# A change to a kernel

A Trainium2 kernel in raw Bass. Each change is traced through the code before it is run; then its result is given, and at the end why.

## The inputs

From the reference program:

~~~python
D_MODEL = 1024
BATCH = 1
SEQ = 2048
DEPTH = 1
CTX_LEN = 256
GRID_W = 64
D_MIX = D_MODEL
CHUNK = 128
EPS = 1e-6
RET_HEADS = 4
RET_WIDTH = D_MIX // 2
RET_DK = RET_WIDTH // RET_HEADS
RET_DV = RET_WIDTH // RET_HEADS
ROPE_BASE = 10000.0
SSD_WIDTH = D_MIX - RET_WIDTH
SSD_HEADDIM = 64
SSD_HEADS = SSD_WIDTH // SSD_HEADDIM
SSD_GROUPS = 2
SSD_HPG = SSD_HEADS // SSD_GROUPS
SSD_STATE = 128
SSD_CONV = 5
SSD_CONV_CH = SSD_WIDTH + 2 * SSD_GROUPS * SSD_STATE
D_PROJ = 4 * RET_WIDTH + SSD_WIDTH + SSD_CONV_CH + 2 * SSD_HEADS
MOE_GROUPS = 4
EXPERTS_PER_GROUP = 8
N_EXPERTS = MOE_GROUPS * EXPERTS_PER_GROUP
TOP_K = 2
D_EXPERT = D_MODEL // 2
MOE_BLOCK = 128
kernel_name = "hybrid_retention_ssd_hmoe_prefix_dit"
~~~

The reference program's inputs, by name, type and shape:

~~~text
x: float32 [1, 2048, 1024]
c: float32 [1, 1024]
ctx: float32 [1, 256, 1024]
c_ctx: float32 [1024]
w_mod: float32 [1, 1024, 6144]
b_mod: float32 [1, 6144]
norm_pre_mix: float32 [1, 1024]
norm_post_mix: float32 [1, 1024]
norm_pre_ffn: float32 [1, 1024]
norm_post_ffn: float32 [1, 1024]
w_in: float32 [1, 1024, 3600]
w_out: float32 [1, 1024, 1024]
ret_decay_f: float32 [1, 4]
ret_decay_b: float32 [1, 4]
ret_gn_w: float32 [1, 512]
ssd_conv_w: float32 [1, 5, 1024]
ssd_conv_b: float32 [1, 1024]
ssd_dt_bias_f: float32 [1, 8]
ssd_dt_bias_b: float32 [1, 8]
ssd_a_log_f: float32 [1, 8]
ssd_a_log_b: float32 [1, 8]
ssd_d: float32 [1, 8]
ssd_norm_w: float32 [1, 512]
moe_w_rg: float32 [1, 1024, 4]
moe_b_rg: float32 [1, 4]
moe_w_re: float32 [1, 4, 1024, 8]
moe_b_re: float32 [1, 4, 8]
moe_w_gate: float32 [1, 32, 1024, 512]
moe_w_up: float32 [1, 32, 1024, 512]
moe_w_down: float32 [1, 32, 512, 1024]
~~~

## The kernel

This version passes the check below. Parts that the changes do not touch are left out, as marked.

~~~python
from contextlib import ExitStack
import numpy as np
import concourse.bass as bass
from concourse import mybir
F32 = mybir.dt.float32
I32 = mybir.dt.int32
F32R = mybir.dt.float32r
U32 = mybir.dt.uint32
ALU = mybir.AluOpType
ACT = mybir.ActivationFunctionType
AX = mybir.AxisListType.X
P = 128
D = 1024
KD = D // P
SEQ = 2048
CTX = 256
NT = (SEQ + CTX) // P
NCT = CTX // P
NL = SEQ // P
# ... lines 20 to 30 left out
NE = 32
DE = 512
STRIDE = SEQ
SKIP = 1 << 20
IDS = 3
# ... lines 36 to 38 left out
    def __init__(self, sem, per=1, credit=0):
        self.sem, self.per, self.credit = sem, per, credit
    def at(self, turn, n=None):
        return turn * self.per + (self.credit + (self.per if n is None else n))
class Landing:
    def __init__(self, sems, dmas=1, credit=0):
        self.sems, self.dmas, self.credit = sems, dmas, credit
    def sem(self, slot):
        return self.sems[slot]
    def at(self, use):
        return use * (16 * self.dmas) + (16 * self.dmas + self.credit)
# ... lines 50 to 57 left out
    def counter(self, name, per=1, credit=0):
        return Counter(self.semaphore(name), per, credit)
    def landing(self, name, slots=1, dmas=1, credit=0):
        return Landing([self.semaphore(f"{name}{s}") for s in range(slots)], dmas, credit)
# ... lines 62 to 65 left out
    def sb(self, name, shape, dt=F32, stack=None):
        return (stack or self.keep).enter_context(self.nc.sbuf_tensor(name, shape, dt))
# ... lines 68 to 88 left out
        "Dtot": kit.sb("Dtot", [P, 2, RH], stack=st),
        "sf": kit.sb("sf", [P, 2, 2, 512], stack=st),
    }
def routing_globals_of(kit):
    return {
        "tri": kit.sb("tri", [P, 5, P]),
        "mod": kit.sb("mod", [P, 4, D]),
# ... lines 96 to 101 stand in the diff
    v = dram[bass.ds(t, 1), :, :] if lo is None else dram[bass.ds(t, 1), :, lo:hi]
    return v.rearrange("o p f -> p (o f)")
def modulation(nc, kit, io, g, dram):
    NMOD = 4
    with ExitStack() as st:
        raw = kit.sb("w_in_whole", [P, 2, KD // 2, 512], stack=st)
        raw_in = kit.landing("w_first_in", 2)
# ... lines 109 to 126 left out
        row = kit.counter("mod_row", 1, credit=2)
# ... lines 128 to 131 left out
        def _(sp):
            for n, src in enumerate((io["c"].rearrange("a d -> (a d)"), io["c_ctx"])):
                sp.dma_start(ccol[:, n, :], src.rearrange("(k p) -> p k", p=P), allow_slow_non_contiguous=True).then_inc(c_in.sem(0), 16)
            sp.dma_start(ncol[:, :], io["norm_pre_mix"].rearrange("o (k p) -> p (o k)", p=P), allow_slow_non_contiguous=True).then_inc(n_in.sem(0), 16)
# ... lines 136 to 139 left out
            def load_mod(t):
                if t >= 2:
                    sp.wait_ge(row_acc.sem, row_acc.at(t - 2))
                    sp.wait_ge(row.sem, row.at(t - 2))
                sp.dma_start(wm[:, t % 2], wsrc[t]).then_inc(w_in.sem(t % 2), 16)
                sp.dma_start(bm[:, t % 2], bsrc[t].to_broadcast([P, 512])).then_inc(w_in.sem(t % 2), 16)
# ... lines 146 to 171 left out
        def _(pe):
            pe.sem_inc(row_acc.sem, row_acc.credit)
            pe.wait_ge(spread.sem, spread.at(0))
            for t, use, s in pairs(pe, 0, NMOD):
                pe.wait_ge(w_in.sem(s), w_in.at(use))
                pe.wait_ge(row.sem, row.at(t - 2))
# ... lines 178 to 180 left out
            pe.wait_ge(row.sem, row.at(NMOD - 1))
# ... lines 182 to 186 left out
        def _(dve):
            dve.sem_inc(row.sem, row.credit)
            dve.wait_ge(silu.sem, silu.at(0))
            nc.vector.tensor_copy(both[:, :, 0:64], csil[:, 0, :, None].to_broadcast([P, KD, 64])).then_inc(spread.sem, 1)
            nc.vector.tensor_copy(both[:, :, 64:P], csil[:, 1, :, None].to_broadcast([P, KD, 64])).then_inc(spread.sem, 1)
# ... lines 192 to 195 left out
            for t, splits in enumerate(((0,), (1, 2), (3,), ())):
                dve.wait_ge(row_acc.sem, row_acc.at(t))
                dve.wait_ge(w_in.sem(t % 2), w_in.at(t // 2))
                nc.vector.tensor_tensor(shift_scale[:, t * 512:(t + 1) * 512], acc[:, t % 2], bm[:, t % 2], ALU.add).then_inc(row.sem, 1)
# ... lines 200 to 202 left out
            dve.wait_ge(row.sem, row.at(NMOD - 1))
# ... lines 204 to 207 left out
            nc.vector.scalar_tensor_tensor(out=g["cols"][:, 1], in0=g["cols"][:, 1], scalar=1.0,
                                           in1=ncol[:, :, None].to_broadcast([P, KD, 2]), op0=ALU.add, op1=ALU.mult)
            low(4)
            low(5)
def rstd_root(nc, g, pool, eps_added, turn, n, out, ssq, count):
    w = out.shape[-1]
    nc.gpsimd.tensor_tensor(out, ssq, g["eps"][:, EPS_OF[count]:EPS_OF[count] + w], ALU.add).then_inc(eps_added.sem, 1)
    pool.wait_ge(eps_added.sem, eps_added.at(turn, n))
    return nc.gpsimd.tensor_tensor(out, out, g["neghalf"][:, 0:w], ALU.pow)
def projection(nc, kit, io, g, dram):
# ... lines 218 to 233 left out
    with ExitStack() as st:
# ... lines 235 to 251 left out
        x_in = kit.landing("x_in", 2)
# ... lines 253 to 257 left out
        wls = kit.counter("w_low_ready")
# ... lines 259 to 265 left out
        hTl = kit.counter("hT_low_ready", 2, credit=2)
# ... lines 267 to 292 left out
        def taken(p, o, ctx):
# ... lines 294 to 296 left out
        def _(sp):
            xsrc = io["x"].rearrange("o (t p) d -> (o t) p d", p=P)
            wsrc = io["w_in"].rearrange("o (k p) f -> p (o k) f", p=P)
            def load_x(t, pair):
                for j in range(2):
                    sp.wait_ge(xnorm.sem, xnorm.at(t - 1, j + 1))
                    src = io["ctx"][0, j * P:(j + 1) * P, :] if pair is None else tile_of(xsrc, pair * 2 + j)
                    sp.dma_start(xt[:, j], src).then_inc(x_in.sem(j), 16)
            def load_w(chunk):
                for n, (c, ks) in enumerate(PIECES):
                    if c != chunk:
                        continue
                    if n >= 2:
                        sp.wait_ge(wls.sem, wls.at(n - 2))
# ... lines 311 to 318 left out
            def store(p, turn, pair, ctx):
                if ctx and p:
                    sp.wait_ge(edve[p].sem, edve[p].at(turn, taken(p, 6, ctx)))
                    sp.wait_ge(eact[p].sem, eact[p].at(turn, taken(p, 8, ctx)))
# ... lines 323 to 325 left out
                if p:
                    sp.dma_start(dram["dt"][:, bass.ds(pair * (2 * P), 2 * P)], dt).then_inc(dt_out.sem(0), 16)
                    sp.dma_start(dram["ch"][:, :, bass.ds(pair * (2 * P), 2 * P)].rearrange("c p t -> p c t"), ch[:]).then_inc(ch_out.sem(0), 16)
                first = (0, 3 * 512)[p]
                lo, hi = (SKIPPED[p] * 256 if ctx else 0), (3 * 512, 2 * 512)[p]
                for j in range(2):
                    if lo < hi:
                        sp.dma_start(tile_of(dram["tok"], pair * 2 + j, first + lo, first + hi), tok[:, j, lo:hi]).then_inc(tok_out.sem(j), 16)
# ... lines 334 to 369 left out
        def _(act):
# ... lines 371 to 373 left out
            def square(t, j):
                act.wait_ge(x_in.sem(j), x_in.at(t))
                act.wait_ge(xTd.sem, xTd.at(t - 1, j + 1))
                nc.scalar.activation(xn[:, j], xt[:, j], ACT.Square, accum_out=stat[:, j, 0:1]).then_inc(ssq.sem, 1)
            def modulate(t, s, j, ctx):
                act.wait_ge(xTd.sem, xTd.at(t, j + 1))
                act.wait_ge(hTl.sem, hTl.at(t, j) if j else hTl.at(t - 1))
# ... lines 381 to 423 left out
        def _(pe):
# ... lines 425 to 438 left out
            def products(t, p, turn, s, ctx, o):
                c, j = OUTS[p][o]
                bank = acc[:, o % NB]
                if c in LAST:
                    pe.wait_ge(wls.sem, wls.at(LAST[c]))
# ... lines 444 to 460 left out
            def body(t, p, turn, s, ctx, following):
                pe.wait_ge(hTl.sem, hTl.at(t))
# ... lines 463 to 475 left out
        def _(dve):
# ... lines 477 to 480 left out
            dve.sem_inc(hTl.sem, hTl.credit)
# ... lines 482 to 484 left out
            def low_h(t, s, j):
                dve.wait_ge(hTh.sem, hTh.at(t, j + 1))
                part, high_ = (h[:, s, :, j * P:(j + 1) * P] for h in (hl, hh))
                nc.vector.tensor_tensor(part, hraw[:], high_.bitcast(F32), ALU.subtract).then_inc(hTl.sem, 1)
            def low(chunk):
                for n, (c, ks) in enumerate(PIECES):
                    if c == chunk:
                        whole, high_, low_ = piece(n)
                        dve.wait_ge(whs.sem, whs.at(n))
                        nc.vector.tensor_tensor(low_, whole, high_.bitcast(F32), ALU.subtract).then_inc(wls.sem, 1)
            def turned(t, turn, j, n, o):
# ... lines 496 to 508 left out
                nc.vector.tensor_tensor(to, to, ra[:], ALU.add).then_inc(edve[0].sem, 1)
# ... lines 510 to 531 left out
            def between():
                for c in LEAVES:
                    low(c)
                dve.wait_ge(wls.sem, wls.at(len(PIECES) - 1))
            turns(dve, body, between)
def convolution(nc, kit, io, g, dram):
# ... lines 538 to 541 left out
    with ExitStack() as st:
# ... lines 543 to 585 left out
        def _(sp):
# ... lines 587 to 589 left out
            for k in range(CONV):
                sp.dma_start(cw[:, k], io["ssd_conv_w"][0, k, :].rearrange("(c p) -> p c", p=P), allow_slow_non_contiguous=True).then_inc(one, 16)
# ... lines 592 to 603 left out
            def load(t, use, s):
                sp.wait_ge(tap.sem, tap.at(t - 2 + 1, 0))
                src = tile_of(dram["ch"], t)
                sp.dma_start(u[:, s, 2:2 + CTX], src[:, 0:CTX]).then_inc(u_in.sem(s), 16)
                sp.dma_start(u[:, s, LAT + 2:LAT + 2 + SEQ], src[:, CTX:CTX + SEQ]).then_inc(u_in.sem(s), 16)
# ... lines 609 to 625 left out
        def _(pool):
# ... lines 627 to 641 left out
            for t in range(NMOD):
# ... lines 643 to 646 left out
                row, half = t // 2, slice(t % 2 * 512, (t % 2 + 1) * 512)
# ... lines 648 to 775 left out
def states(nc, kit, io, g, dram):
    TURNS = NT + NCT
    with ExitStack() as st:
# ... lines 779 to 783 left out
        sb = kit.sb("s_sb", [P, 2, 2, 512], stack=st)
# ... lines 785 to 810 left out
        def _(sp):
            def load(t, ring, use, s, tile, back, state, stored):
                n = ring[1]
                sp.wait_ge(ups.sem, ups.at(t - 4))
                sp.wait_ge(kds.sem, kds.at(t - 4))
                sp.dma_start(kv[:, n], tile_of(dram["tok"], tile, 512, 3 * 512)).then_inc(kv_in.sem(n), 16)
                sp.wait_ge(turned.sem, turned.at(t - 4))
                sp.dma_start(uc[:, n], dram["u"][0:6, :, bass.ds(tile * P, P)].rearrange("c p t -> p c t")).then_inc(u_in.sem(n), 16)
# ... lines 819 to 859 left out
        def _(act):
            act.sem_inc(bts.sem, bts.credit)
            def body(t, ring, use, s, tile, back, state, stored):
                if stored:
                    act.wait_ge(news.sem, news.at(t - 1))
                    act.dma_start(tile_of(dram["sb"], tile), state[:, s].rearrange("p a b -> p (a b)")).then_inc(s_out.sem(s), 16)
# ... lines 866 to 872 left out
        def _(dve):
            dve.sem_inc(xws.sem, xws.credit)
            dve.sem_inc(news.sem, news.credit)
            def body(t, ring, use, s, tile, back, state, stored):
# ... lines 877 to 889 left out
                for n in (1, 0):
                    nc.vector.tensor_tensor(state[:, 1 - s, n], sd[:, n], up[:, s, n], ALU.add).then_inc(news.sem, 1)
            turns(dve, body)
def mixing(nc, kit, io, g, dram):
    with ExitStack() as st:
# ... lines 895 to 899 left out
        sb = kit.sb("m_sb", [P, 2, 2, 512], stack=st)
# ... lines 901 to 928 left out
        y_out = kit.landing("m_y_out", 2, credit=16)
# ... lines 930 to 970 left out
        def _(sp):
            for s in range(2):
                sp.sem_inc(y_out.sem(s), y_out.credit)
            def load(t, use, s, tile):
                sp.wait_ge(turned.sem, turned.at(t - 2, 2))
                sp.wait_ge(kds.sem, kds.at(t - 2))
                issue_qk(s, tile)
                sp.wait_ge(yssd.sem, yssd.at(t - 2))
                issue_u(s, tile)
                sp.wait_ge(upr.sem, upr.at(t - 2))
                sp.wait_ge(ssd_gated.sem, ssd_gated.at(t - 2))
                sp.wait_ge(ret_gated.sem, ret_gated.at(t - 2))
                issue_tok(s, tile)
            def issue_qk(s, tile):
                sp.dma_start(qkt[:, s], tile_of(dram["tok"], tile, 0, 2 * 512)).then_inc(qk_in.sem(s), 16)
            def issue_u(s, tile):
                sp.dma_start(uc[:, s], dram["u"][:, :, bass.ds(tile * P, P)].rearrange("c p t -> p c t")).then_inc(u_in.sem(s), 16)
                sp.dma_start(sb[:, s].rearrange("p a b -> p (a b)"), tile_of(dram["sb"], tile)).then_inc(sb_in.sem(s), 16)
            def issue_tok(s, tile):
                sp.dma_start(tok[:, s], tile_of(dram["tok"], tile, 2 * 512, 5 * 512)).then_inc(tok_in.sem(s), 16)
            for half in range(2):
                sp.dma_start(dcol[half * 64:half * 64 + 64, :], io["ssd_d"].rearrange("o (c h) -> o h c", h=2)[:, half].to_broadcast([64, 4]), allow_slow_non_contiguous=True).then_inc(d_in.sem(0), 16)
# ... lines 993 to 1002 left out
        def _(pool):
# ... lines 1004 to 1009 left out
            def body(t, use, s):
# ... lines 1011 to 1020 left out
                if there(t):
                    pool.wait_ge(yrs.sem, yrs.at(t, 2))
                    pool.wait_ge(y_out.sem(s), y_out.at(use - 1))
# ... lines 1024 to 1112 left out
        def _(act):
# ... lines 1114 to 1122 left out
            def body(t, use, s):
# ... lines 1124 to 1150 left out
                if there(t):
                    act.wait_ge(rstd.sem, rstd.at(t, 2))
                    act.wait_ge(y_out.sem(s), y_out.at(use - 1))
# ... lines 1154 to 1156 left out
                    act.dma_start(tile_of(dram["y"], t + NCT), yc[:, s]).then_inc(y_out.sem(s), 16)
            turns(act, body)
            for s in range(2):
                act.wait_ge(y_out.sem(s), y_out.at(NL // 2 - 1))
        @block.vector
        def _(dve):
# ... lines 1163 to 1167 left out
            def body(t, use, s):
                if there(t):
# ... lines 1170 to 1175 left out
                    nc.vector.tensor_tensor(L[:].rearrange("p (c r) n -> p c r n", c=SG), L[:].rearrange("p (c r) n -> p c r n", c=SG),
                                            bank[:, 7, 0:SG * P].rearrange("p (c n) -> p c n", c=SG).unsqueeze(2).to_broadcast([P, SG, SH // SG, P]), ALU.mult).then_inc(gate.sem, 1)
# ... lines 1178 to 1184 left out
                    nc.vector.tensor_tensor(g["sf"][:, 1 - s, 0], sd[:, 0], bank[:, 4], ALU.add).then_inc(news.sem, 1)
# ... lines 1186 to 1193 left out
                if there(t):
# ... lines 1195 to 1202 left out
                    nc.vector.tensor_tensor(g["sf"][:, 1 - s, 1], sd[:, 1], bank[:, 7], ALU.add).then_inc(news.sem, 1)
                    dve.wait_ge(ysum.sem, ysum.at(t, 2))
                    nc.vector.tensor_tensor(t3[:], t3[:], t2[:], ALU.add).then_inc(ysum.sem, 1)
                    dve.wait_ge(yssd.sem, yssd.at(t, 2))
                    dve.wait_ge(ysum.sem, ysum.at(t, 3))
                    nc.vector.tensor_tensor(t3[:], t3[:], bank[:, 1], ALU.add).then_inc(ysum.sem, 1)
# ... lines 1209 to 1216 left out
def residual(nc, kit, io, g, dram):
    with ExitStack() as st:
# ... lines 1219 to 1231 left out
        h2 = kit.sb("r_h2", [P, 2, D], stack=st)
        pT = kit.ps("r_pT", [P, KD, P], st)
        py = kit.ps("r_py", [P, 2, 2, 512], st)
# ... lines 1235 to 1238 left out
        row = kit.sb("o_row", [P, NL], I32, stack=st)
        token = kit.sb("o_token", [P, NL, 2, IDS], I32, stack=st)
        none = kit.sb("o_none", [P, NE * STRIDE // P // 4, IDS], I32, stack=st)
        spare = kit.sb("o_one_up", [P, P], stack=st)
# ... lines 1243 to 1258 left out
        e4 = kit.sb("o_e4", [P, 2, NG], stack=st)
        den = kit.sb("o_den", [P, 2, 1], stack=st)
        ex = kit.sb("o_ex", [P, 2, 1], stack=st)
        dn = kit.sb("o_dn", [P, 1], stack=st)
        rank = kit.sb("o_rank", [P, NE], stack=st)
        wr2 = kit.sb("o_wr2", [P, 2, NE], stack=st)
        sl = kit.sb("o_sl", [P, 2], stack=st)
# ... lines 1266 to 1272 stand in the diff
        zero = kit.sb("o_zero", [P, D // 2], stack=st)
        ys_init = kit.landing("rows_summed_init")
        spared = kit.counter("o_spare_rows_set")
        step = kit.counter("o_step")
        asked = kit.counter("o_exp_done", 2)
        ranked = kit.counter("o_ranked")
        counted = kit.counter("o_counted")
# ... lines 1280 to 1286 left out
        x_in = kit.landing("r_x_in", 2)
# ... lines 1288 to 1291 left out
        wls = kit.counter("r_w_low_ready")
# ... lines 1293 to 1317 left out
        def _(sp):
# ... lines 1319 to 1321 left out
            def load_y(t, use, s):
                sp.dma_start(y[:, s], tile_of(dram["y"], t + NCT)).then_inc(y_in.sem(s), 16)
            def load_x(t, use, s):
                sp.dma_start(x[:, s], tile_of(io["x"].rearrange("o (t p) d -> (o t) p d", p=P), t)).then_inc(x_in.sem(s), 16)
# ... lines 1326 to 1328 left out
            sp.dma_start(spare[:], io["rel"][:, 2, :]).then_inc(spare_in.sem(0), 16)
            sp.dma_start(iota[:], io["iota8"]).then_inc(o_in.sem(0), 16)
            sp.dma_start(row[:], io["tokens"]).then_inc(o_in.sem(0), 16)
# ... lines 1332 to 1335 left out
            sp.dma_start(br[:, 0:NG], io["moe_b_rg"].to_broadcast([P, NG])).then_inc(one, 16)
            sp.dma_start(br[:, NG:NG + NE], io["moe_b_re"].rearrange("o g e -> o (g e)").to_broadcast([P, NE])).then_inc(one, 16)
            for t in range(2, NL):
# ... lines 1339 to 1342 left out
                if t == 3:
                    sp.wait_ge(wls.sem, wls.at(KD - 1))
# ... lines 1345 to 1347 left out
        def _(pool):
            nc.gpsimd.memset(none[:, :, 0], SKIP).then_inc(zeroed.sem, 1)
            nc.gpsimd.memset(none[:, :, 2], 0).then_inc(zeroed.sem, 1)
# ... lines 1351 to 1355 left out
            pool.wait_ge(spare_in.sem(0), spare_in.at(0))
            nc.gpsimd.tensor_scalar(none[:, :, 1], spare[:], float(SEQ - 1), None, ALU.add).then_inc(spared.sem, 1)
            pool.wait_ge(spared.sem, spared.at(0))
            for part in dram["ids"].rearrange("(q p n) o -> q p (n o)", q=4, p=P):
                pool.dma_start(part, none[:].rearrange("p n o -> p (n o)")).then_inc(ids_init.sem(0), 16)
            halves = dram["ys"].rearrange("(p a) (h d) -> p (a h) d", p=P, h=2)
            pool.dma_start(halves, zero[:].unsqueeze(1).to_broadcast([P, halves.shape[1], D // 2])).then_inc(ys_init.sem(0), 16)
# ... lines 1363 to 1368 stand in the diff
            def body(t, use, s):
                if there(t - 1):
                    pool.wait_ge(ssq_x.sem, ssq_x.at(t - 1))
                    rstd_root(nc, g, pool, eps_x, t - 1, 1, ss[:, 3:4], ss[:, 1:2], D).then_inc(rstd_x.sem, 1)
                if there(t - 4):
                    r = t - 4
                    if r == 0:
                        pool.wait_ge(ids_init.sem(0), ids_init.at(0))
                        pool.wait_ge(ruled.sem, ruled.at(0))
                    pool.wait_ge(step.sem, placed_at(r, NB))
                    for k in range(2):
                        pool.indirect_dma_start(dram["ids"], bass.IndirectOffsetOnAxis(ap=g["slots"][:, k, r:r + 1], axis=0), token[:, r, k], None).then_inc(ids_out.sem(0), 16)
# ... lines 1381 to 1387 left out
        def _(pe):
            for x_ in (hTt, lgp):
                pe.sem_inc(x_.sem, x_.credit)
            ident = g["ident"][:, :]
            def body(t, use, s):
# ... lines 1393 to 1401 left out
                if there(t):
# ... lines 1403 to 1406 left out
                    for k in range(KD):
                        pe.wait_ge(wls.sem, wls.at(k))
# ... lines 1409 to 1413 left out
                if there(t - 1):
# ... lines 1415 to 1419 left out
                    for k in range(KD):
                        m = nc.tensor.transpose(pT[:, k], h2[:, 1 - s, k * P:(k + 1) * P], ident)
# ... lines 1422 to 1443 left out
        def _(act):
            def body(t, use, s):
# ... lines 1446 to 1452 left out
                if there(t - 1):
                    act.wait_ge(x1s.sem, x1s.at(t - 1))
                    nc.scalar.activation(sq[:], x1[:, 1 - s], ACT.Square, accum_out=ss[:, 1:2]).then_inc(ssq_x.sem, 1)
                    act.dma_start(tile_of(dram["x1"], t - 1), x1[:, 1 - s]).then_inc(x1_out.sem(1 - s), 16)
# ... lines 1457 to 1471 left out
                if there(t - 1):
# ... lines 1473 to 1475 left out
                    act.dma_start(tile_of(dram["h2"].rearrange("(t p) d -> t p d", p=P), t - 1), h2[:, 1 - s]).then_inc(h2_out.sem(1 - s), 16)
# ... lines 1477 to 1481 left out
        def _(dve):
# ... lines 1483 to 1489 left out
            def choose(r):
# ... lines 1491 to 1498 left out
                V.tensor_tensor(l8[:, s, 0:NG], pl[:, 0:NG], br[:, 0:NG], ALU.add).then_inc(lgs.sem, 1)
                V.tensor_tensor(le[:].rearrange("p a b -> p (a b)"), pl[:, NG:NG + NE], br[:, NG:NG + NE], ALU.add).then_inc(lgs.sem, 1)
# ... lines 1501 to 1506 left out
                link(V.tensor_tensor(w32[:], le[:], og[:].unsqueeze(2).to_broadcast([P, NG, EPG]), ALU.mult))
                link(V.tensor_reduce(s8[:], w32[:].rearrange("p g e -> p e g"), AX, ALU.add))
# ... lines 1509 to 1513 left out
                for k in range(2):
                    link(V.tensor_tensor(oh[:, s, k].rearrange("p (g e) -> p g e", g=NG), og[:].unsqueeze(2).to_broadcast([P, NG, EPG]),
                                         o8[:, k].unsqueeze(1).to_broadcast([P, NG, EPG]), ALU.mult))
                link(V.tensor_tensor(both[:, s], oh[:, s, 0], oh[:, s, 1], ALU.add))
            def place(r):
                s = r % 2
                if r == 0:
                    dve.wait_ge(ruled.sem, ruled.at(0))
                dve.wait_ge(asked.sem, asked.at(r))
                link(V.scalar_tensor_tensor(out=dn[:], in0=ex[:, s], scalar=1.0, in1=den[:, s], op0=ALU.add, op1=ALU.mult))
# ... lines 1524 to 1529 left out
                link(V.tensor_tensor(summed[:], summed[:], both[:, s], ALU.add))
                link(V.tensor_tensor(rank[:], pr[:, 0:NE], first[:], ALU.add))
                link(V.tensor_tensor(wr2[:], oh[:, s], rank[:].unsqueeze(1).to_broadcast([P, 2, NE]), ALU.mult))
                link(V.tensor_reduce(sl[:], wr2[:], AX, ALU.add))
                link(V.tensor_copy(g["slots"][:, :, r], sl[:]))
                if r == NL - 1:
                    link(V.tensor_scalar(nb[:], pr[0:1, NE:2 * NE], 1.0, float(P - 1), ALU.max, ALU.add))
                    link(V.tensor_single_scalar(g["blocks"][:], nb[:], 7, ALU.arith_shift_right))
            def body(t, use, s):
# ... lines 1539 to 1541 left out
                if isinstance(t, int) and t == -1:
                    for k in range(KD + 1):
                        if k < KD:
                            nc.vector.tensor_scalar(w[:, k], w[:, k], g["wn"][:, k:k + 1], 1.0 if k < 4 else 512.0 ** 0.5, ALU.mult, ALU.mult).then_inc(wsc.sem, 1)
                        if k:
                            dve.wait_ge(whs.sem, whs.at(k - 1))
                            nc.vector.tensor_tensor(wl[:, k - 1], w[:, k - 1], wh[:, k - 1].bitcast(F32), ALU.subtract).then_inc(wls.sem, 1)
                if there(t - 1):
# ... lines 1550 to 1552 left out
                    nc.vector.scalar_tensor_tensor(out=h2[:, 1 - s], in0=x1[:, 1 - s], scalar=ss[:, 3:4], in1=g["mod"][:, 2], op0=ALU.mult, op1=ALU.mult).then_inc(h2m.sem, 1)
                    dve.wait_ge(h2m.sem, h2m.at(t - 1))
                    nc.vector.tensor_tensor(h2[:, 1 - s], h2[:, 1 - s], g["mod"][:, 1], ALU.add).then_inc(h2s.sem, 1)
                if there(t):
# ... lines 1557 to 1561 left out
                    dve.wait_ge(x_in.sem(s), x_in.at(use))
# ... lines 1563 to 1565 left out
                    nc.vector.tensor_tensor(x1[:, s], yn[:], x[:, s], ALU.add).then_inc(x1s.sem, 1)
# ... lines 1567 to 1572 left out
def load_third(eng, io, raw, e, third, landed):
    for n, src in enumerate(("moe_w_gate", "moe_w_up")):
        if third < 2:
            to = raw[:, third].rearrange("p (k n f) -> p k n f", k=KD, n=2)[:, :, n]
            eng.dma_start(to, io[src][0, bass.ds(e, 1), :, third * 256:(third + 1) * 256].rearrange("o (k p) f -> p (o k) f", p=P)).then_inc(landed, 16)
        else:
            to = raw[:, third, n * THIRD // 2:(n + 1) * THIRD // 2].rearrange("p (k f) -> p k f", k=2)
            eng.dma_start(to, io["moe_w_down"][0, bass.ds(e, 1), n * 256:(n + 1) * 256].rearrange("o (k p) f -> p (o k) f", p=P)).then_inc(landed, 16)
def experts(nc, kit, io, g, dram):
    MAXB = NL
    HALF = THIRD // 2
    with ExitStack() as st:
        raw = g["e_raw"]
# ... lines 1586 to 1593 stand in the diff
        hid = kit.sb("e_hid", [P, DE], stack=st)
        hT = kit.sb("e_hT", [P, 2, DE // P, P], F32R, stack=st)
        y = kit.sb("e_y", [P, D], stack=st)
        pX = kit.ps("e_pX", [P, KD, P], st)
        pG = kit.ps("e_pG", [P, 2, 2, 256], st)
        pH = kit.ps("e_pH", [P, 2, 4, P], st)
        pY = kit.ps("e_pY", [P, 2, 512], st)
        w_in = g["e_w_in"]
        ids_in = kit.landing("e_ids_in")
        x_in = kit.landing("e_x_in")
        y_out = kit.landing("e_y_out")
# ... lines 1605 to 1613 stand in the diff
        xTs = kit.counter("e_xT_high_ready", 1, credit=1)
# ... lines 1615 to 1627 stand in the diff
            count = eng.alloc_register("e_block")
            eng.reg_mov(count, 0)
            at = eng.alloc_register("e_row")
            left = eng.alloc_register("e_blocks_left")
            def one(following):
                body(eng.snap(count, min_val=0, max_val=2 * NE), eng.snap(at, min_val=0, max_val=NE * STRIDE - P), following)
                eng.reg_add(count, count, 1)
                eng.reg_add(at, at, P)
            def expert(e, following):
                blocks = eng.value_load(g["blocks"][0:1, bass.ds(e, 1)], min_val=1, max_val=MAXB)
# ... lines 1638 to 1640 left out
                if following is None:
                    with eng.Fori(0, blocks) as j:
                        one(None)
                else:
# ... lines 1645 to 1648 left out
                    one(following)
            with eng.Fori(0, NE - 1) as e:
                expert(e, e + 1)
            expert(NE - 1, None)
            return count
        @block.sync
        def _(sp):
            with sp.Fori(1, NE) as e:
                for third in range(3):
                    sp.wait_ge(wls.sem, wls.at(e - 1, 2 * third + 2))
# ... lines 1659 to 1712 stand in the diff
            for x_ in (xTt, prodG, hTt, prodY):
                pe.sem_inc(x_.sem, x_.credit)
            ident = g["ident"][:, :]
            def turn_x(b):
                pe.wait_ge(x_in.sem(0), x_in.at(b))
                pe.wait_ge(xTl.sem, xTl.at(b - 1))
                for k in range(KD):
                    m = nc.tensor.transpose(pX[:, k], xb[:, k * P:(k + 1) * P], ident)
                m.then_inc(xTt.sem, 1)
            def turn_h(b, half):
                pe.wait_ge(hids.sem, hids.at(b, half + 1))
                pe.wait_ge(hTl.sem, hTl.at(b - 1, half + 1))
                for c in range(2):
                    m = nc.tensor.transpose(pH[:, half, c], hid[:, (2 * half + c) * P:(2 * half + c + 1) * P], ident)
                m.then_inc(hTt.sem, 1)
            def body(b, row, following, e=None):
                for half in range(2):
                    pe.wait_ge(hids.sem, hids.at(b - 1, half + 1))
                    pe.wait_ge(xTs.sem, xTs.at(b))
                    pe.wait_ge(wls.sem, wls.at(expert_of[0], 2 * half + 2))
                    for k in range(KD):
                        w = slice(k * 512, (k + 1) * 512)
                        nc.tensor.matmul(pG[:, half], xT[:, 0, k], wh[:, half, w], start=(k == 0), stop=False)
                        nc.tensor.matmul(pG[:, half], xT[:, 0, k], wl[:, half, w], start=False, stop=False)
                    pe.wait_ge(xTl.sem, xTl.at(b))
                    for k in range(KD):
                        m = nc.tensor.matmul(pG[:, half], xT[:, 1, k], wh[:, half, k * 512:(k + 1) * 512], start=False, stop=(k == KD - 1))
# ... lines 1740 to 1743 left out
                pe.wait_ge(ya.sem, ya.at(b - 1))
                pe.wait_ge(yd.sem, yd.at(b - 1))
                pe.wait_ge(wls.sem, wls.at(expert_of[0], 6))
                for k in range(DE // P):
                    for part, with_ in ((0, wh), (0, wl), (1, wh)):
                        if k % 2 == 0:
                            part_ready = hTl if part else hTs
# ... lines 1751 to 1762 left out
        def _(act):
            for x_ in (xTs, sgs, hTs, ya):
                act.sem_inc(x_.sem, x_.credit)
            def xT_copy(b):
                act.wait_ge(xTt.sem, xTt.at(b))
# ... lines 1768 to 1774 left out
            def body(b, row, following):
                for half in range(2):
                    act.wait_ge(prodG.sem, prodG.at(b, half + 1))
                    nc.scalar.activation(sg[:, half], pG[:, half, 0], ACT.Silu).then_inc(sgs.sem, 1)
                    if following is not None and half == 0:
                        high(following, 0)
                for half in range(2):
                    act.wait_ge(hTt.sem, hTt.at(b, half + 1))
                    act.wait_ge(prodY.sem, prodY.at(b - 1))
                    nc.scalar.activation(hT[:, 0, 2 * half:2 * half + 2], pH[:, half, 0:2], ACT.Copy).then_inc(hTs.sem, 1)
                    if half == 0:
                        xT_copy(b + 1)
# ... lines 1787 to 1793 stand in the diff
            high(0, 0)
            high(0, 1)
            xT_copy(0)
            high(0, 2)
# ... lines 1798 to 1805 stand in the diff
            def low(e, third):
                for n in range(2):
                    part = slice(n * HALF, (n + 1) * HALF)
                    dve.wait_ge(whs.sem, whs.at(e, 2 * third + n + 1))
                    nc.vector.tensor_tensor(wl[:, third, part], raw[:, third, part], wh[:, third, part].bitcast(F32), ALU.subtract).then_inc(wls.sem, 1)
            def body(b, row, following):
                for half in range(2):
# ... lines 1813 to 1820 stand in the diff
                    dve.wait_ge(hTs.sem, hTs.at(b, half + 1))
# ... lines 1822 to 1843 stand in the diff
    B = 4
    with ExitStack() as st:
        yy = kit.sb("c_yy", [P, B, D], stack=st)
        x1 = kit.sb("c_x1", [P, B, D], stack=st)
        v = kit.sb("c_v", [P, B, D], stack=st)
        sq = kit.sb("c_sq", [P, D], stack=st)
        ss = kit.sb("c_ss", [P, B, 2], stack=st)
        y_in = kit.landing("c_y_in", B)
        x_in = kit.landing("c_x_in", B)
# ... lines 1853 to 1864 left out
        def _(sp):
            for t in range(NL):
                if t >= B:
                    sp.wait_ge(outs.sem, outs.at(t - B))
                sp.dma_start(yy[:, t % B], dram["ys"][t * P:(t + 1) * P, :]).then_inc(y_in.sem(t % B), 16)
                sp.dma_start(x1[:, t % B], dram["x1"][t]).then_inc(x_in.sem(t % B), 16)
# ... lines 1871 to 1888 left out
        def _(dve):
            for t in range(NL):
# ... lines 1891 to 1896 left out
                dve.wait_ge(x_in.sem(s), x_in.at(t // B))
                nc.vector.tensor_tensor(v[:, s], v[:, s], x1[:, s], ALU.add).then_inc(outs.sem, 1)
def program(nc, io):
    kit = Kit(nc)
    g = globals_of(kit)
    def scratch(name, shape):
        return nc.dram_tensor(name, shape, F32).ap()
    dram = {
# ... lines 1905 to 1911 left out
        "h2": scratch("second_norm", (SEQ, D)),
        "ids": nc.dram_tensor("tokens_sorted", (NE * STRIDE, IDS), I32).ap(),
        "ys": scratch("rows_summed", (SEQ + P, D)),
# ... lines 1915 to 1918 left out
    for stage in (modulation, projection, convolution, states, mixing, residual, experts, combine):
# ... lines 1920 to 1930 left out
        stage(nc, kit, io, g, dram)
# ... lines 1932 to 1936 left out
_OUTS = [((1, SEQ, D), 'float32')]
def constants():
# ... lines 1939 to 1941 left out
    t = np.arange(SEQ)
    ang = np.stack([(t // 64)[:, None] * freq, (t % 64)[:, None] * freq], 1)
    cos = np.repeat(np.cos(ang)[:, :, None], 2, 2).reshape(SEQ, P)
    sin = np.stack([-np.sin(ang), np.sin(ang)], 2).reshape(SEQ, P)
# ... lines 1946 to 1951 left out
    return {
# ... lines 1953 to 1958 left out
        "tokens": (np.arange(NL)[None, :] * P + i[:, None]).astype(np.int32),
# ... lines 1960 to 1966 left out
    arrays, io = {}, {}
# ... lines 1968 to 1970 left out
        io[name] = nc.dram_tensor(f"in_{name}_dram", a.shape, _mybir.dt.from_np(a.dtype), kind="ExternalInput").ap()
# ... lines 1972 to 1978 left out
~~~

## The check

Each version is built for the chip and then run in the instruction-level simulator with its race detector on. The run must end, and the outputs must be finite and agree with the reference within bounds. A version can fail by a data race, a semaphore race, a deadlock, NaN or inf, wrong values, a read of memory that it has not written, or a refusal by the build. The simulator fills memory that was never written with NaN and refuses most reads of bytes that still belong to an earlier tile.

## Change 1, to the kernel above

~~~diff
--- before.py
+++ after.py
@@ -96,6 +96,7 @@
         "wn": kit.sb("wn", [P, KD]),
         "slots": kit.sb("slots", [P, 2, NL], I32),
         "blocks": kit.sb("blocks", [1, NE], I32),
+        "spare": kit.sb("spare_row", [P, 1], I32),
         "e_raw": kit.sb("e_w_whole", [P, 3, THIRD]),
     }
 def tile_of(dram, t, lo=None, hi=None):
@@ -1266,7 +1267,7 @@
         nb = kit.sb("o_nb", [1, NE], I32, stack=st)
         o_in = kit.landing("o_const_in", dmas=2)
         spare_in = kit.landing("o_spare_in")
-        ruled = kit.counter("o_const_ready", 8)
+        ruled = kit.counter("o_const_ready", 9)
         ids_init = kit.landing("o_ids_init", dmas=4)
         ids_out = kit.landing("o_ids_out", dmas=2)
         zeroed = kit.counter("o_zeroed", 6)
@@ -1363,6 +1364,7 @@
             pool.wait_ge(o_in.sem(0), o_in.at(0))
             for n in range(NG):
                 nc.gpsimd.tensor_scalar(first[:, n * EPG:(n + 1) * EPG], iota[:], float(STRIDE), float(n * EPG * STRIDE), ALU.mult, ALU.add).then_inc(ruled.sem, 1)
+            nc.gpsimd.tensor_scalar(g["spare"][:], row[:, 0:1], SEQ, None, ALU.add).then_inc(ruled.sem, 1)
             for k in range(2):
                 nc.gpsimd.tensor_scalar(token[:, :, k, 0], row[:], 0, None, ALU.add).then_inc(ruled.sem, 1)
                 nc.gpsimd.tensor_scalar(token[:, :, k, 1], row[:], 0, None, ALU.add).then_inc(ruled.sem, 1)
@@ -1586,8 +1588,7 @@
         wh = kit.sb("e_w_high", [P, 3, THIRD], F32R, stack=st)
         wl = kit.sb("e_w_low", [P, 3, THIRD], F32R, stack=st)
         ids = kit.sb("e_ids", [P, IDS], I32, stack=st)
-        weight = kit.sb("e_row_weight", [P, 1], stack=st)
-        held = kit.sb("e_rows_held", [P, 2], I32, stack=st)
+        held = kit.sb("e_rows_held", [P, 3, IDS], I32, stack=st)
         xb = kit.sb("e_x", [P, D], stack=st)
         xT = kit.sb("e_xT", [P, 2, KD, P], F32R, stack=st)
         sg = kit.sb("e_sg", [P, 2, 256], stack=st)
@@ -1605,9 +1606,6 @@
         held_on = kit.counter("e_rows_held_on")
         taken = kit.counter("e_rows_taken")
         none = kit.counter("e_rows_none", 4)
-        spared = kit.counter("e_rows_spared")
-        none_in = kit.landing("e_spare_rows_in")
-        weighed = kit.counter("e_row_weight_on", 1, credit=1)
         whs = kit.counter("e_w_high_ready", 6)
         wls = kit.counter("e_w_low_ready", 6, credit=6)
         xTt = kit.counter("e_x_transposed", 1, credit=1)
@@ -1615,13 +1613,13 @@
         xTl = kit.counter("e_xT_low_ready", 1, credit=1)
         prodG = kit.counter("e_gate_up", 2, credit=2)
         sgs = kit.counter("e_silu", 2, credit=2)
-        hids = kit.counter("e_hidden", 2, credit=2)
+        hids = kit.counter("e_hidden", 2, credit=6)
         hTt = kit.counter("e_hidden_transposed", 2, credit=2)
         hTs = kit.counter("e_hT_high_ready", 2, credit=2)
         hTl = kit.counter("e_hT_low_ready", 2, credit=2)
         prodY = kit.counter("e_down", 1, credit=1)
-        ya = kit.counter("e_y_act", 1, credit=2)
-        yd = kit.counter("e_y_dve", 1, credit=2)
+        ya = kit.counter("e_y_act", 1, credit=3)
+        yd = kit.counter("e_y_dve", 1, credit=3)
         junk = kit.counter("e_paused")
         block = st.enter_context(nc.Block())
         def over_blocks(eng, body, enter=None):
@@ -1659,54 +1657,53 @@
                     load_third(sp, io, raw, e, third, w_in.sem(third))
         @block.gpsimd
         def _(pool):
-            def gather():
-                pool.indirect_dma_start(xb[:], None, dram["h2"], bass.IndirectOffsetOnAxis(ap=ids[:, 0:1], axis=0), bounds_check=SEQ - 1, oob_is_err=False).then_inc(x_in.sem(0), 16)
-            nc.gpsimd.memset(xb[:], 0.0).then_inc(none.sem, 1)
-            nc.gpsimd.memset(y[:], 0.0).then_inc(none.sem, 1)
-            pool.dma_start(held[:, 0:1], io["tokens"][:, 0:1], allow_slow_non_contiguous=True).then_inc(none_in.sem(0), 16)
-            pool.wait_ge(none_in.sem(0), none_in.at(0))
-            for at in (ids[:, 1:2], held[:, 1:2]):
-                nc.gpsimd.tensor_scalar(at, held[:, 0:1], SEQ, None, ALU.add).then_inc(none.sem, 1)
-            pool.wait_ge(none.sem, none.at(0))
-            nc.gpsimd.tensor_copy(held[:, 0:1], held[:, 1:2]).then_inc(spared.sem, 1)
-            pool.wait_ge(spared.sem, spared.at(0))
-            pool.wait_ge(none.sem, none.at(0))
-            pool.indirect_dma_start(dram["ys"], bass.IndirectOffsetOnAxis(ap=held[:, 1:2], axis=0), y[:], None, compute_op=ALU.add).then_inc(y_out.sem(0), 16)
-            def advance(b):
+            def shift(b):
                 pool.wait_ge(y_out.sem(0), b * 16 + 16)
                 pool.sem_inc(junk.sem, 1)
-                nc.gpsimd.tensor_copy(held[:, 1:2], held[:, 0:1]).then_inc(held_on.sem, 1)
+                pool.wait_ge(hids.sem, hids.at(b - 3))
+                pool.sem_inc(junk.sem, 1)
+                nc.gpsimd.tensor_copy(held[:, 0:2], held[:, 1:3]).then_inc(held_on.sem, 1)
+            def take(b):
                 pool.wait_ge(held_on.sem, held_on.at(b))
                 pool.sem_inc(junk.sem, 1)
-                nc.gpsimd.tensor_copy(held[:, 0:1], ids[:, 1:2]).then_inc(taken.sem, 1)
+                pool.wait_ge(x_in.sem(0), b * 16 + 16)
+                pool.sem_inc(junk.sem, 1)
+                nc.gpsimd.tensor_copy(held[:, 2], ids[:]).then_inc(taken.sem, 1)
+            def gather(b):
+                pool.wait_ge(xTt.sem, xTt.at(b - 1))
+                pool.sem_inc(junk.sem, 1)
+                pool.indirect_dma_start(xb[:], None, dram["h2"], bass.IndirectOffsetOnAxis(ap=ids[:, 0:1], axis=0), bounds_check=SEQ - 1, oob_is_err=False).then_inc(x_in.sem(0), 16)
+            def scatter(b):
+                pool.wait_ge(held_on.sem, held_on.at(b))
+                pool.sem_inc(junk.sem, 1)
+                pool.wait_ge(ya.sem, ya.at(b - 3))
+                pool.wait_ge(yd.sem, yd.at(b - 3))
+                pool.sem_inc(junk.sem, 1)
+                pool.indirect_dma_start(dram["ys"], bass.IndirectOffsetOnAxis(ap=held[:, 0, 1:2], axis=0), y[:], None, compute_op=ALU.add).then_inc(y_out.sem(0), 16)
+            pool.wait_ge(none.sem, none.at(0))
+            pool.indirect_dma_start(dram["ys"], bass.IndirectOffsetOnAxis(ap=held[:, 0, 1:2], axis=0), y[:], None, compute_op=ALU.add).then_inc(y_out.sem(0), 16)
+            pool.indirect_dma_start(xb[:], None, dram["h2"], bass.IndirectOffsetOnAxis(ap=ids[:, 1:2], axis=0), bounds_check=SEQ - 1, oob_is_err=False).then_inc(x_in.sem(0), 16)
+            def load(b, row, following):
+                shift(b)
+                take(b)
                 pool.wait_ge(taken.sem, taken.at(b))
                 pool.sem_inc(junk.sem, 1)
-            def scatter(b):
-                pool.wait_ge(ya.sem, b + 1)
-                pool.wait_ge(yd.sem, b + 1)
-                pool.sem_inc(junk.sem, 1)
-                pool.indirect_dma_start(dram["ys"], bass.IndirectOffsetOnAxis(ap=held[:, 1:2], axis=0), y[:], None, compute_op=ALU.add).then_inc(y_out.sem(0), 16)
-            def load(b, row, following):
-                advance(b)
-                pool.wait_ge(xTt.sem, xTt.at(b - 1))
-                pool.sem_inc(junk.sem, 1)
-                pool.wait_ge(weighed.sem, weighed.at(b - 1))
-                pool.sem_inc(junk.sem, 1)
                 pool.dma_start(ids[:], dram["ids"][bass.ds(row, P), :]).then_inc(ids_in.sem(0), 16)
+                scatter(b)
                 pool.wait_ge(ids_in.sem(0), ids_in.at(b))
                 pool.sem_inc(junk.sem, 1)
-                gather()
-                scatter(b)
+                gather(b)
             count = over_blocks(pool, load)
             b = pool.snap(count, min_val=0, max_val=2 * NE)
-            advance(b)
-            pool.wait_ge(xTt.sem, xTt.at(b - 1))
-            pool.sem_inc(junk.sem, 1)
-            gather()
+            shift(b)
+            take(b)
             scatter(b)
-            advance(b + 1)
+            gather(b)
+            shift(b + 1)
             scatter(b + 1)
-            pool.wait_ge(y_out.sem(0), b * 16 + 48)
+            shift(b + 2)
+            scatter(b + 2)
+            pool.wait_ge(y_out.sem(0), b * 16 + 64)
             pool.sem_inc(junk.sem, 1)
         @block.tensor
         def _(pe):
@@ -1787,7 +1784,7 @@
                 if following is not None:
                     high(following, 1)
                 act.wait_ge(prodY.sem, prodY.at(b))
-                act.wait_ge(y_out.sem(0), b * 16 + 48)
+                act.wait_ge(y_out.sem(0), b * 16 + 64)
                 nc.scalar.activation(y[:, 0:512], pY[:, 0], ACT.Copy).then_inc(ya.sem, 1)
                 if following is not None:
                     high(following, 2)
@@ -1798,8 +1795,12 @@
             over_blocks(act, body)
         @block.vector
         def _(dve):
-            for x_ in (xTl, hids, hTl, yd, wls, weighed):
+            for x_ in (xTl, hids, hTl, yd, wls):
                 dve.sem_inc(x_.sem, x_.credit)
+            nc.vector.tensor_copy(ids[:], g["spare"][:, 0:1].to_broadcast([P, IDS])).then_inc(none.sem, 1)
+            nc.vector.tensor_copy(held[:], g["spare"][:, 0:1].unsqueeze(2).to_broadcast([P, 3, IDS])).then_inc(none.sem, 1)
+            nc.vector.memset(y[:], 0.0).then_inc(none.sem, 1)
+            nc.vector.memset(xb[:], 0.0).then_inc(none.sem, 1)
             def xT_low(b):
                 dve.wait_ge(xTs.sem, xTs.at(b))
                 nc.vector.tensor_tensor(xT[:, 1], pX[:], xT[:, 0].bitcast(F32), ALU.subtract).then_inc(xTl.sem, 1)
@@ -1813,8 +1814,8 @@
                     dve.wait_ge(sgs.sem, sgs.at(b, half + 1))
                     dve.wait_ge(hTt.sem, hTt.at(b - 1, half + 1))
                     if half == 0:
-                        dve.wait_ge(weighed.sem, weighed.at(b))
-                    nc.vector.scalar_tensor_tensor(out=hid[:, half * 256:(half + 1) * 256], in0=sg[:, half], scalar=weight[:, 0:1], in1=pG[:, half, 1], op0=ALU.mult, op1=ALU.mult).then_inc(hids.sem, 1)
+                        dve.wait_ge(taken.sem, taken.at(b + 2))
+                    nc.vector.scalar_tensor_tensor(out=hid[:, half * 256:(half + 1) * 256], in0=sg[:, half], scalar=held[:, 1, 2:3].bitcast(F32), in1=pG[:, half, 1], op0=ALU.mult, op1=ALU.mult).then_inc(hids.sem, 1)
                     if following is not None and half == 0:
                         low(following, 0)
                 for half in range(2):
@@ -1822,22 +1823,16 @@
                     nc.vector.tensor_tensor(hT[:, 1, 2 * half:2 * half + 2], pH[:, half, 0:2], hT[:, 0, 2 * half:2 * half + 2].bitcast(F32), ALU.subtract).then_inc(hTl.sem, 1)
                     if half == 0:
                         xT_low(b + 1)
-                weigh(b + 1)
                 if following is not None:
                     low(following, 1)
                 dve.wait_ge(prodY.sem, prodY.at(b))
-                dve.wait_ge(y_out.sem(0), b * 16 + 48)
+                dve.wait_ge(y_out.sem(0), b * 16 + 64)
                 nc.vector.tensor_copy(y[:, 512:D], pY[:, 1]).then_inc(yd.sem, 1)
                 if following is not None:
                     low(following, 2)
-            def weigh(b):
-                dve.wait_ge(hids.sem, hids.at(b - 1))
-                dve.wait_ge(x_in.sem(0), x_in.at(b))
-                nc.vector.tensor_copy(weight[:], ids[:, 2:3].bitcast(F32)).then_inc(weighed.sem, 1)
             low(0, 0)
             low(0, 1)
             xT_low(0)
-            weigh(0)
             low(0, 2)
             over_blocks(dve, body)
 def combine(nc, kit, io, g, dram):
~~~

### Trace

1. Hunks in order.
 - Globals gain `"spare"`, `[P, 1]` I32.
 - `ruled` goes from 8 to 9 per turn, and one gpsimd `tensor_scalar` writes `g["spare"]`.
 - `weight` leaves; `held` becomes `[P, 3, IDS]` I32.
 - `spared`, `none_in` and `weighed` leave.
 - Credits: `hids` 2 to 6, `ya` and `yd` 2 to 3.
 - The gpsimd stream of `experts` becomes `shift`, `take`, `gather(b)`, `scatter(b)`, with one opening scatter and one opening gather.
 - ACT and DVE wait for `b * 16 + 64` on `y_out` instead of `+ 48`.
 - DVE initialises `ids`, `held`, `y` and `xb`, and scales by `held[:, 1, 2:3]` after `taken.at(b + 2)`; `weigh` leaves.

2. `ruled`: increments are NG = 4 for `first`, 1 for spare, 2 x 2 for token, so 9, and `at(0)` = 9. The spare write reads `row[:, 0:1]` after `o_in`. It holds 2048 + p, from 2048 to 2175, and `rows_summed` has SEQ + P = 2176 rows, so every spare row is in bounds. Growth is 4 bytes plus a few tens of bytes, so no space sum is needed.

3. Opening values. DVE makes four increments of `none` (per 4, credit 0), and gpsimd waits for `none.at(0)` = 4. All of `ids`, `held`, `y` and `xb` are therefore written before the first DMA that uses them. The int copies carry at most 2175, exact in fp32 (the Trainium skill's "VectorE: DVE Perf Modes" gives exactness below 2^24). `[P, 1]` broadcasts to `[P, IDS]` and `[P, 3, IDS]` fit. This closes.

4. Credits. `hids.at(b - 1, half + 1)` at b = 0 is -2 + 6 + 1 = 5, then 6, both met by credit 6. `hids.at(b - 3)` is 2b + 2, which at b = 0 is 2, at b = 3 is 8, meaning both halves of block 0. `ya.at(b - 1)` at b = 0 is 3, met by credit 3; `ya.at(b - 3)` at b = 3 is 4, meaning block 0's copy. These agree.

5. Rows in `held`. After `shift(b)` and `take(b)`, slot 2 has block b-1's ids, slot 1 has b-2's, slot 0 has b-3's. `scatter(b)` sends y through slot 0, so y of block b-3, and it waits for `ya.at(b - 3)` and `yd.at(b - 3)`. ACT writes y for block b at `b * 16 + 64`, that is the opening scatter plus scatters 0 to b+2; at b = 0 it is 64, four scatters. Then scatter(3) sends block 0. The y buffer is ordered both ways. Slot 1 holds block b's weight after turn b+2, and `shift(b + 3)` waits for `hids.at(b)`. That overwrite is closed too.

6. `ids`: is it overwritten while in use? `take(b)` waits for x_in >= 16b + 16. With the opening gather counted, that means gathers up to b-1 have landed, so their offsets have been read. The reload waits for `taken.at(b)`. Closed, and it fixes what a value of `x_in` now means: gather(b) lands at 16b + 32.

7. Who else waits on `x_in`? The unchanged PE lines are `pe.wait_ge(x_in.sem(0), x_in.at(b))` in `turn_x(b)`. The declaration `x_in = kit.landing("e_x_in")` is outside the diff, with dmas = 1 and credit = 0, so `at(b)` = 16b + 16. For b = 0 this is 16. The opening gather, whose offsets are 2048 + p against `bounds_check=SEQ - 1`, supplies exactly 16. `turn_x(0)` is released by the dummy gather, before gather(0).

8. Is gather(0) held behind that transpose? It waits for `xTt.at(b - 1)` = `at(-1)` = -1 + 1 + 1 = 1, and PE gives that as credit. Its other predecessors at b = 0, beside `none`, `held_on` and `taken`:
 - `y_out` >= 16, from the opening scatter;
 - `hids` >= 2, credit;
 - `x_in` >= 16, the opening gather;
 - `ya`, `yd` >= 1, credit;
 - `ids_in` >= 16, its own load.
 None depends on `turn_x(0)`. PE reads `xb` in eight transposes after 16; gather(0) writes `xb[:]` with nothing between them. On b = 1, `turn_x(1)` needs 32, met by gather(0), while gather(1) needs `xTt.at(0)` = 2, the end of `turn_x(0)` only. So these two waits alone do not order reading and writing of `xb`. At a middle b = 20, PE waits 336, gathers through 19, and gather(20) waits `xTt` 21, turn 19 done. The same holds for these two waits on every trip.

9. Could a longer chain close it? For `turn_x(b)` against gather(b), gpsimd's waits on computed work, beside `xTt.at(b - 1)`, are `hids.at(b - 3)`, `ya.at(b - 3)` and `yd.at(b - 3)`. Those finish with block b-3, whose body transposes at most x of b-2. They do not reach turn b. At b = 0 no chain closes it. The values may be off as well: `turn_x(0)` can take the dummy rows as block 0, while the weights come from the right block's ids.

10. Last trips, N blocks. `take` runs for 0 to N, so `taken` ends at N + 1. DVE on block N-1 waits for `taken.at(N + 1)` = N + 2. The tail has `shift(b + 1)` and `shift(b + 2)` without a `take`. DVE would stop there, `hids` for block N-1 would not arrive, and `shift(N + 2)`, which needs `hids.at(N - 1)`, would stop too. This is a certain hang, but at the end of the stage.

11. Early progress. Block 0's `taken.at(2)` = 3 needs gather(1), hence `xTt` >= 2 from `turn_x(0)`, which runs. scatter(2) needs `ya.at(-1)` = 3, credit. The kernel moves through block 0, so the hang is not met early.

12. Weighing: two faults stand. The unordered pair on `xb` is open at gather(0); the hang needs the last block. Wrong values would follow if neither stopped the run. Under a race detector the first event expected is the gather into `xb` against PE's transposes, long before DVE's unmet wait on `taken`. The forecast is a data race.

Verdict before the run: it fails with a data race (chance of passing: 3 in 100).

### Result

The version failed with a data race.

~~~text
RaceCondition: Single-core race (core 0)
WRITE(e_x) without proper synchronization with prior op READ(e_x) which is PE instruction #6685, but this WRITE is only synchronized with PE instructions through #6684. The current op is SDMA packets on SWDGE queue 0 (qPoolDynamic) engines 0,1,2,3,4,5,6,7,8,9,10,11,12,13,14,15 (#53 on engine 0).
Prior Instruction I-10160 :  PE Matmult wait:S[e_xT_low_ready]>=1 out=[dt.float32@e_pX_set:[[1024, 128], [1, 128]]] in=[dt.float32@ident_set:[[128, 128], [1, 128]], dt.float32@e_x_set:[[1024, 128], [1, 128]]] start_tensor_calc=True stop_tensor_calc=True is_transpose=True tile_size=(128, 128) tile_position=(0, 0) 
Current Instruction I-9935 :  PL DMACopy out=[dt.float32@e_x_set:[[1024, 128], [1, 1024]]] in=[dt.float32@second_norm_set:[[1024, 2048], [1, 1024]], dt.int32@e_ids_set:[[3, 128], [1, 1]], R[Pool_val_2047_9933]] queue=qPoolDynamic mode=Copy oob_is_err=False cce_op=AluOpType.bypass single_packet=False ant_dge_precooked=False  update:S[e_x_in0]+=16
~~~

## Trying a fix

Step 8's pair: I-10160 (PE #6685, `e_xT_low_ready`>=1) is in `turn_x(0)`; I-9935 is `gather(0)`, synchronized only through #6684. `x_in.at(b)` must count the opening gather, hence credit 16. Step 10's missing `taken` increment is supplied by `take(b + 1)` in the tail.

~~~diff
--- before.py
+++ after.py
@@ -1602,5 +1602,5 @@
         w_in = g["e_w_in"]
         ids_in = kit.landing("e_ids_in")
-        x_in = kit.landing("e_x_in")
+        x_in = kit.landing("e_x_in", credit=16)
         y_out = kit.landing("e_y_out")
         held_on = kit.counter("e_rows_held_on")
@@ -1701,4 +1701,5 @@
             gather(b)
             shift(b + 1)
+            take(b + 1)
             scatter(b + 1)
             shift(b + 2)
~~~

`turn_x(b)` now waits for 16b + 32, the landing of `gather(b)`, and `gather(b + 1)` waits for that transpose. With N blocks, gathers reach 16N + 32, enough for `turn_x(N)` and `take(N + 1)`; `taken` reaches N + 2, what DVE's last block needs. The risk left is the I32 copy of weight bits above 2^24, which may round them slightly, and waits in left-out lines. A pass is likely. Chance of passing: 82 in 100.

The patched version passed the check.

The run confirms the forecast: the race is gone and the end is reached, though the two hunks ran only together and the patched version was not run on a chip. The patch cures the fault and keeps the change whole. The last block's scaling waits for the tail gather, as other blocks wait for theirs. A pass within bounds does not show that the I32 copy keeps every weight bit.

## Why change 1 failed

Where nothing else orders the reader behind a transfer, its wait must count the increment of the transfer whose data it guards; a priming increment shifts every value after it. The rule comes from the code's counting. Before the change the gathers of the blocks and one tail gather alone incremented `x_in`, so 16b + 16 included turn b's own gather. The raw `b * 16 + 16` in `take` stays right, since it means gather(b - 1).

The second rule concerns the end: a wait on turn b + 2 needs that turn's increment after the last block too.

A chip would be harmed by the race: PE may transpose the dummy rows or partly overwritten ones (not run), since PE's wait does not count the increment that says that `gather(0)`'s data has landed.

The trace in hindsight. The forecast was right, and steps 7 and 8 decided it. Step 9 leans on PE body lines left out. It also does not name the chain that orders the pair from b = 1 on: `turn_x(b)` follows `turn_h(b - 1, 0)`, whose `hids` wait leads through DVE's `taken.at(b + 1)` and the `x_in` wait in `take(b + 1)` to `gather(b)`. Step 10's hang was never run by itself, but it holds on recount: `taken` ends at N + 1, while DVE's last block wants N + 2. One link the trace leaves unsaid: in the tail, `shift(b + 1)` reads slot 2 after `take(b)` with no direct wait on `taken`. DVE's `taken.at(b + 2)` orders it, since that shift waits for `hids.at(b - 2)`, whose block waited for `taken.at(b)`.

To carry over. When a change adds a priming DMA that increments an existing landing semaphore, recount every unchanged wait on that semaphore, on every engine, and check that its value still counts the transfer that the wait guards. Recount the last trips as well: a wait on a later turn needs that turn's increment in the tail.
